# A change to a kernel

A Trainium2 kernel in raw Bass. Each change is traced through the code before it is run; then its result is given, and at the end why.

## The inputs

From the reference program:

~~~python
D_MODEL = 1024
BATCH = 1
SEQ = 512
DEPTH = 2
DEC_BATCH = 1
DEC_SEQ = 32
PAST_LEN = 128
CHUNK = 64
HEAD_DIM = 64
A_HEADS = 4
A_PREV_CHUNKS = 8
A_BAND = A_PREV_CHUNKS * CHUNK
A_REL_CLIP = 128
B_HEADS = 8
B_NOPE = 64
B_ROPE = 32
B_V = 64
B_Q_RANK = 384
B_KV_RANK = 256
ROPE_THETA = 10000.0
MLA_SCALE = (B_NOPE + B_ROPE) ** -0.5
Q_BLOCK = 128
C_HEADS = 4
C_KV_HEADS = 2
C_GROUP = C_HEADS // C_KV_HEADS
C_WINDOW = 128
C_BAND = (C_WINDOW // CHUNK) * CHUNK
T5_BUCKETS = 32
T5_MAX_DIST = 128
A_WIDTH = A_HEADS * HEAD_DIM
B_WIDTH = B_HEADS * B_V
C_WIDTH = C_HEADS * HEAD_DIM
MIX_WIDTH = A_WIDTH + B_WIDTH + C_WIDTH
IN_SIZES = (A_WIDTH, A_WIDTH, A_WIDTH, B_Q_RANK, B_KV_RANK, B_ROPE, C_WIDTH, C_KV_HEADS * HEAD_DIM, C_KV_HEADS * HEAD_DIM)
IN_WIDTH = sum(IN_SIZES)
IN_OFFSETS = tuple(int(o) for o in np.cumsum(IN_SIZES)[:-1])
FFN_HIDDEN = 2816
FFN_RESIDUAL = 0.5
EPS = 1e-6
NEG = -1e30
F32 = jnp.float32
kernel_name = 'hybrid_streaming_encoder_step'
~~~

The reference program's inputs, by name, type and shape:

~~~text
x_prompt: float32 [1, 512, 1024]
x_sample: float32 [1, 32, 1024]
cache_a_k: float32 [2, 1, 128, 4, 64]
cache_a_v: float32 [2, 1, 128, 4, 64]
cache_b_ckv: float32 [2, 1, 128, 256]
cache_b_krope: float32 [2, 1, 128, 32]
cache_c_k: float32 [2, 1, 128, 2, 64]
cache_c_v: float32 [2, 1, 128, 2, 64]
ffn1_norm: float32 [2, 1024]
ffn1_w_gu: float32 [2, 1024, 5632]
ffn1_w_down: float32 [2, 2816, 1024]
mix_norm: float32 [2, 1024]
w_in: float32 [2, 1024, 1952]
a_rel_bias: float32 [2, 257, 4]
b_q_norm: float32 [2, 384]
b_kv_norm: float32 [2, 256]
b_w_uq: float32 [2, 384, 8, 96]
b_w_uk: float32 [2, 256, 8, 64]
b_w_uv: float32 [2, 256, 8, 64]
c_sinks: float32 [2, 4]
t5_bias: float32 [32, 4]
w_out: float32 [2, 1024, 1024]
ffn2_norm: float32 [2, 1024]
ffn2_w_gu: float32 [2, 1024, 5632]
ffn2_w_down: float32 [2, 2816, 1024]
final_norm: float32 [1024]
~~~

## The kernel

This version passes the check below. Parts that the changes do not touch are left out, as marked.

~~~python
import math
from contextlib import ExitStack
import numpy as np
import concourse.bass as bass
from concourse import mybir
DEPTH, D, F = 2, 1024, 2816
SEQ, SAMPLE, PAST = 512, 32, 128
T = SEQ + SAMPLE
TK = T + PAST
HALF = T // 2
KHALF = TK // 2
P = 128
KD = D // P
# ... lines 14 to 20 left out
KQ, KKV = RQ // P, RKV // P
# ... lines 22 to 26 left out
PHASES = 2
PAIR_N = NH // PHASES
BLOCK = 4 * P
ORDER = [k for i in range(KD // 2) for k in (i, KD // 2 + i)]
# ... lines 31 to 34 left out
RAW, PAIRS, LEAD = 4, 4, 2
# ... lines 36 to 45 left out
DOWN_PAIR = (2, 1, 0, 3)
# ... lines 47 to 115 left out
FREED = {unit: used_before(unit) for unit in MADE}
USED_FIRST = 2 - min(FREED.values())
# ... lines 118 to 145 left out
def pair_index(p, n):
    return p * PAIR_N + n
W_CQ, W_CKV, W_KR, W_AV, W_CV, W_AK, W_AQ, W_CQC, W_CK = 0, 3, 5, 6, 8, 9, 11, 13, 15
G_MIX, G_FFN2, G_NEXT, G_Q, G_KV, GAINS = 0, KD, 2 * KD, 3 * KD, 3 * KD + KQ, 3 * KD + KQ + KKV
# ... lines 150 to 168 left out
TR_LAG, PV_LAG = 4, 6
# ... lines 170 to 197 left out
EXTRA_AT = (list(range(1, 1 + FIRST_OUT)) + list(range(FIRST_B + 7, FIRST_B + 7 + 2 * (len(EXTRA_OUT) - AT_END), 2))
# ... lines 199 to 205 left out
X_BANK, O_BANKS = 3, (6, 7)
# ... lines 207 to 218 left out
def key_range(n):
    t, g, _ = ITEMS[n]
    first = max(0, t - 1) if g == "C" else 0
# ... lines 222 to 231 left out
def encoder_program(nc, x_in, w_stream, w_mla, gains_in, first_gain, tables_in, bias_in, consts_in,
# ... lines 233 to 236 left out
    with ExitStack() as ctx:
        def sb(name, shape, dt=f32, stack=ctx):
            return stack.enter_context(nc.sbuf_tensor(name, shape, dt))
        def sem(name):
            return ctx.enter_context(nc.semaphore(name))
# ... lines 242 to 249 left out
        with ExitStack() as a:
            rstd = sb("rstd", [P, T], f32, a)
            gate = sb("gate", [P, T], f32, a)
            up = sb("up", [P, T], f32, a)
# ... lines 254 to 262 left out
        gains = sb("gains", [P, GAINS])
        gain0 = sb("gain0", [P, KD])
# ... lines 265 to 270 left out
            xg_lo = sb("xg_lo", [P, KD, T], f32r, a)
        with ExitStack() as a:
            q_place = sb("q_place", [P, 2, KD, T], f32, a)
        sb("place_of_xg", [P, 2 * KD * T])
# ... lines 275 to 280 stand in the diff
            sb("place_of_hidden", [P, 2 * PAIR_N * T], f32, a)
            t_hi = sb("t_hi", [P, 4, KD // 2, HALF], f32r, a)
            with ExitStack() as e:
                t_sum = sb("t_sum", [P, 4, KD // 2, HALF], f32, e)
            with ExitStack() as e:
                t_lo = sb("t_lo", [P, 4, KD // 2, HALF], f32r, e)
# ... lines 287 to 341 left out
        X_OF, Y_OF, Z_OF = (0, 2), (1, 3), (6, 7)
# ... lines 343 to 348 left out
        chunk_used = sem("chunk_used")
        result_read = sem("result_read")
# ... lines 351 to 353 left out
        xg_hi_set, xg_set = sem("xg_hi_set"), sem("xg_set")
        sq_one, sq_sum = sem("sq_one"), sem("sq_sum")
        norm_summed = sem("norm_summed")
        rms_set, rstd_set = sem("rms_set"), sem("rstd_set")
        sums_made = sem("sums_made")
        s1_copied, p5_copied, u2_copied = sem("s1_copied"), sem("p5_copied"), sem("u2_copied")
        c11_read, c12_read, c21_read, c22_read = sem("c11_read"), sem("c12_read"), sem("c21_read"), sem("c22_read")
        gate_scaled, gate_silu, h_made = sem("gate_scaled"), sem("gate_silu"), sem("h_made")
# ... lines 362 to 368 stand in the diff
        zq_gained = sem("zq_gained")
        rope_part = sem("rope_part")
        latent_rstd, latent_set = sem("latent_rstd"), sem("latent_set")
        tab_set = sem("tab_set")
# ... lines 373 to 398 left out
        EARLY = 5
        TABLES = 7 * 16
        PL = {zq_hi_set: 1, zq_set: KQ, uq_hi_set: BH, uq_set: BH, output_done: KD // 2, lo_split: UNITS, hi_split: UNITS, chunk_used: UNITS, result_read: JOBS, xg_hi_set: 3 * KD,
              xg_set: 3 * KD, sq_one: 3 * (KD - 1), sq_sum: 3 * KD, norm_summed: NORMS, rms_set: NORMS, rstd_set: NORMS,
# ... lines 403 to 409 stand in the diff
              input_free: KD // 2 - 1, biased: bias_steps(NI), prep_done: PREPS, prep_act: PREPS,
              extra_done: extras_signalled(len(EXTRA) - 1), extra_act: extras_read(len(EXTRA) - 1, False),
              extra_dve: extras_read(len(EXTRA) - 1, True), stores: 4 * 16,
# ... lines 413 to 420 stand in the diff
        def alone(eng):
            eng.wait_ge(const_loaded, 16)
        N_UP1, N_WIN, N_UP2 = 0, 1, 2
        SUMS = ("S1", "S2", "S4", "S3")
        def sum_count(p, n, role):
            return 4 * pair_index(p, n) + SUMS.index(role) + 1
        def tile_count(norm, k):
            return norm * KD + 1 - KD + (k if norm == N_UP2 else ORDER.index(k))
        def t_count(which, kk):
            return (KD // 2) * (which - 1) + kk + 1
        block = ctx.enter_context(nc.Block())
        @block.sync
        def _(sp):
            sp.dma_start(raw[0][:, :], w_stream[0]).then_inc(raw_loaded[0], 16)
            for j in range(1, KD, 2):
                sp.dma_start(x[:, ORDER[j], :], x_in[:, ORDER[j], :]).then_inc(x_loaded[ORDER[j]], 16)
# ... lines 437 to 450 left out
        def _(act):
            def make_hi(l, unit, i=0, lap=0):
                hi, _, total = weights(unit)
                if unit[0] == "up" and unit[3][0] == "S":
                    act.wait_ge(sums_made, nth(sums_made, l, i * 8 + (lap * PL[sums_made] + sum_count(*unit[1:]))))
                    from_ = total
                else:
                    c = chunk_of(unit)[0]
                    act.wait_ge(raw_loaded[c % RAW], l * (16 * CHUNKS // RAW) + (i * 16 + (lap * (16 * CHUNKS // RAW) + (c // RAW + 1) * 16)))
                    from_ = raw_of(unit)
                act.wait_ge(chunk_used, nth(chunk_used, l, i * LOOP_UNITS + (lap * UNITS + FREED[unit])))
                nc.scalar.activation(hi, from_, ACT.Copy).then_inc(hi_split, 1)
            def root(l, k):
                act.wait_ge(norm_summed, nth(norm_summed, l, k + 1))
                nc.scalar.activation(halves(rstd[:, :]), pair(3 if k == N_WIN else SUM_PAIR), ACT.Sqrt, bias=epsb[:, 0:1],
# ... lines 466 to 479 stand in the diff
                if j % 2 == 0:
# ... lines 481 to 488 stand in the diff
                if n > 0:
                    act.wait_ge(c11_read, nth(c11_read, l, i * 2 + g))
                nc.scalar.activation(s1[:, :], banks[:, X_OF[n % 2], 0:HALF], ACT.Copy).then_inc(s1_copied, 1)
            def copy_p5(l, p, n, i):
                g = pair_index(p, n)
                act.wait_ge(chunk_used, nth(chunk_used, l, i * LOOP_UNITS + (USED_AT[("up", p, n, "S1")] + 1)))
                if n > 0:
                    act.wait_ge(c22_read, nth(c22_read, l, i * 2 + g))
                nc.scalar.activation(p5[:, :], banks[:, Y_OF[n % 2], 0:HALF], ACT.Copy).then_inc(p5_copied, 1)
            def copy_u2(l, p, n, i):
                g = pair_index(p, n)
                act.wait_ge(chunk_used, nth(chunk_used, l, i * LOOP_UNITS + (USED_AT[("up", p, n, "S2")] + 1)))
                if n > 0:
                    act.wait_ge(c12_read, nth(c12_read, l, i * 2 + g))
                nc.scalar.activation(u2[:, :], banks[:, X_OF[n % 2], 0:HALF], ACT.Copy).then_inc(u2_copied, 1)
            def silu(l, p, n, i):
                act.wait_ge(gate_scaled, nth(gate_scaled, l, i * 4 + (2 * pair_index(p, n) + 2)))
                if n > 0:
                    act.wait_ge(c21_read, nth(c21_read, l, i * 2 + pair_index(p, n)))
                nc.scalar.activation(gate[:, 0:HALF], banks[:, Z_OF[n % 2], 0:HALF], ACT.Silu)
                nc.scalar.activation(banks[:, Y_OF[n % 2], 0:HALF], banks[:, Y_OF[n % 2], 0:HALF], ACT.Silu).then_inc(gate_silu, 1)
            def hidden_hi(l, p, n, i, tile):
                act.wait_ge(h_made, nth(h_made, l, i * 2 + (pair_index(p, n) + 1)))
# ... lines 512 to 514 left out
            def up_begin(l, p):
                copy_s1(l, p, 0, 0)
                make_hi(l, ("up", p, 0, "S3"))
                copy_p5(l, p, 0, 0)
                make_hi(l, ("up", p, 1, "A11"))
# ... lines 520 to 527 stand in the diff
                more = n + 2 < PAIR_N
# ... lines 529 to 534 stand in the diff
                make_hi(l, ("up", p, n + 1, "A22"), i)
                hidden_hi(l, p, n, i, n if tile is None else tile)
                make_hi(l, ("up", p, n + 2, "A12") if more else ("down", p, 1), i)
                if more:
                    make_hi(l, ("up", p, n + 2, "S1"), i)
                copy_u2(l, p, n + 1, i)
                if more:
                    make_hi(l, ("up", p, n + 2, "S2"), i)
            def down(l, p):
                make_hi(l, ("down", p, 2))
# ... lines 545 to 547 left out
                for u in range(DOWN_UNITS):
                    for unit in made_after(p, u):
                        make_hi(l, unit, lap=int(p == 2 * PHASES - 1 and unit[0] == "up"))
                    j = job_ended(u)
                    if p % PHASES == 1 and j is not None:
                        g = (G_NEXT if p >= PHASES else G_MIX) + ORDER[j]
# ... lines 554 to 560 stand in the diff
                    up_begin(l, p)
                    up_cycle(l, p, 0)
                    with act.Fori(0, LOOP_TIMES) as i:
                        for n in range(LOOP_FIRST, LOOP_FIRST + 2):
                            up_cycle(l, p, n, i, bass.ds(i * 2 + n, 1))
                    up_cycle(l, p, PAIR_N - 2)
# ... lines 567 to 569 left out
            def prep_result(l, slot):
# ... lines 571 to 573 left out
                if kind == "kv_sum":
                    nc.scalar.activation(halves(gate[:, :]), pair(slot), ACT.Sqrt, bias=epsb[:, 0:1], scale=1.0 / RKV).then_inc(prep_act, 1)
                elif kind == "q_sum":
                    nc.scalar.activation(halves(up[:, :]), pair(slot), ACT.Sqrt, bias=epsb[:, 0:1], scale=1.0 / RQ).then_inc(prep_act, 1)
# ... lines 578 to 613 left out
            def items(l):
                for n in range(NI + LAGS):
# ... lines 616 to 634 left out
                    if 0 <= m < NI and group_end(m) is not None:
# ... lines 636 to 638 left out
                        nc.scalar.activation(part, bank, ACT.Copy).then_inc(o_hi_set, 1)
            act.dma_start(gain0[:, :], first_gain).then_inc(gain_loaded, 16)
            for j in range(0, KD, 2):
                act.dma_start(x[:, ORDER[j], :], x_in[:, ORDER[j], :]).then_inc(x_loaded[ORDER[j]], 16)
            act.dma_start(consts[:, :], consts_in).then_inc(const_loaded, 16)
            first = first_five(0)
            make_hi(0, first[0])
            act.wait_ge(gain_loaded, 16)
# ... lines 647 to 658 stand in the diff
            act.wait_ge(eps_set, 1)
            with act.Fori(0, DEPTH) as l:
                act.wait_ge(xg_set, nth(xg_set, l, 0))
                act.dma_start(gains[:, :], gains_in[l]).then_inc(gains_loaded, 16)
                ffn(l, 0)
                root(l, N_WIN)
                act.wait_ge(chunk_used, nth(chunk_used, l, USED_AT[("win", 0)]))
# ... lines 666 to 691 left out
                act.wait_ge(result_read, nth(result_read, l, J_OUT))
# ... lines 693 to 696 left out
                nc.scalar.activation(zq_hi[:, :, :], zq[:, :, :], ACT.Copy).then_inc(zq_hi_set, 1)
# ... lines 698 to 700 left out
                for j in range(KD):
                    m, g = ORDER[j], G_FFN2 + ORDER[j]
                    act.wait_ge(result_read, nth(result_read, l, J_OUT + j + 1))
                    if m < KD // 2:
                        gained_hi(m, gains[:, g:g + 1])
                    if j == KD - 1:
                        for f in range(KD // 2, KD - 1):
# ... lines 708 to 714 stand in the diff
                    elif j == 3:
                        make_hi(l, first_five(PHASES)[0])
                    elif j == 5:
                        for unit in first_five(PHASES)[1:]:
                            make_hi(l, unit)
                ffn(l, 1)
            act.wait_ge(norm_summed, DEPTH * NORMS + 1)
            nc.scalar.activation(halves(rstd[:, :]), pair(0), ACT.Sqrt, bias=epsb[:, 0:1], scale=1.0 / D).then_inc(rms_set, 1)
            act.wait_ge(sq_sum, (DEPTH * NORMS) * KD + INIT[sq_sum])
            act.wait_ge(xg_set, (DEPTH * NORMS + 1) * KD)
            for m in LATE_Y:
                nc.scalar.activation(x[:, m, :], x[:, m, :], ACT.Copy, scale=gains[:, G_NEXT + m:G_NEXT + m + 1]).then_inc(y_gained, 1)
# ... lines 727 to 733 left out
        def _(pool):
# ... lines 735 to 755 left out
                    done = nc.gpsimd.tensor_tensor(total, weights(("up", p, n, "S1"))[2], a11, ALU.subtract)
                elif role == "S4":
                    done = nc.gpsimd.tensor_tensor(total, a12, weights(("up", p, n, "S2"))[2], ALU.subtract)
# ... lines 759 to 778 left out
            def norm(l, k, job, sums_of=None):
                pool.wait_ge(norm_summed, nth(norm_summed, l, k + 1))
                for j in range(KD):
# ... lines 782 to 784 left out
                    if sums_of is not None and j in (3, 5):
                        p, lap = sums_of, int(sums_of == 0)
# ... lines 787 to 826 left out
        def _(dve):
            def make_lo(l, unit, i=0, lap=0):
                hi, lo, total = weights(unit)
                sums = unit[0] == "up" and unit[3][0] == "S"
                from_ = total if sums else raw_of(unit)
                dve.wait_ge(hi_split, nth(hi_split, l, i * LOOP_UNITS + (lap * UNITS + MADE_AT[unit] + 1)))
                if sums and unit[3] in ("S1", "S2"):
                    count = sum_count(*unit[1:]) + 1
                    dve.wait_ge(sums_made, nth(sums_made, l, i * 8 + (lap * PL[sums_made] + count)))
                nc.vector.scalar_tensor_tensor(lo, from_, 1.0, hi.bitcast(f32), ALU.mult, ALU.subtract).then_inc(lo_split, 1)
            def gained_lo(m, column):
                nc.vector.scalar_tensor_tensor(xg_lo[:, m, :], x[:, m, :], column, xg_hi[:, m, :].bitcast(f32),
                                               ALU.mult, ALU.subtract).then_inc(xg_set, 1)
            def reciprocal_root(l, k):
                dve.wait_ge(rms_set, nth(rms_set, l, k + 1))
# ... lines 842 to 870 stand in the diff
                                        ALU.mult).then_inc(gate_scaled, 1)
            def read_c11(l, p, n, i):
                g, bank = pair_index(p, n), Z_OF[n % 2]
# ... lines 874 to 885 stand in the diff
                dve.wait_ge(p5_copied, nth(p5_copied, l, i * 2 + (g + 1)))
                if n > 0:
                    dve.wait_ge(h_made, nth(h_made, l, i * 2 + g))
                nc.vector.tensor_tensor(up[:, HALF:T], banks[:, X_OF[n % 2], 0:HALF], p5[:, :], ALU.add).then_inc(c22_read, 1)
            def make_hidden(l, p, n, i):
                g, z, y = pair_index(p, n), Z_OF[n % 2], Y_OF[n % 2]
                dve.wait_ge(chunk_used, nth(chunk_used, l, i * LOOP_UNITS + (USED_AT[("up", p, n, "A22")] + 1)))
                dve.wait_ge(gate_silu, nth(gate_silu, l, i * 2 + (g + 1)))
                nc.vector.tensor_tensor(banks[:, z, 0:HALF], banks[:, X_OF[n % 2], 0:HALF], gate[:, 0:HALF], ALU.mult).then_inc(c21_read, 1)
                dve.wait_ge(c22_read, nth(c22_read, l, i * 2 + (g + 1)))
                nc.vector.tensor_tensor(banks[:, y, 0:HALF], up[:, HALF:T], banks[:, y, 0:HALF], ALU.mult).then_inc(h_made, 1)
            def hidden_lo(l, p, n, i, tile):
                dve.wait_ge(h_hi_set, nth(h_hi_set, l, i * 2 + (pair_index(p, n) + 1)))
                for half, bank in ((0, Z_OF[n % 2]), (1, Y_OF[n % 2])):
                    columns = slice(half * HALF, (half + 1) * HALF)
                    done = nc.vector.tensor_tensor(h_lo[:, tile, columns], as_tile(banks[:, bank, 0:HALF], tile),
                                                   h_hi[:, tile, columns].bitcast(f32), ALU.subtract)
                done.then_inc(h_set, 1)
            def up_begin(l, p):
                make_lo(l, ("up", p, 0, "S3"))
                make_lo(l, ("up", p, 1, "A11"))
# ... lines 907 to 918 stand in the diff
                else:
                    make_lo(l, ("down", p, 2))
                read_c22(l, p, n, i)
                if n + 1 < PAIR_N:
                    make_lo(l, ("up", p, n + 1, "S3"), i)
# ... lines 924 to 933 stand in the diff
                if more:
                    make_lo(l, ("up", p, n + 2, "S1"), i)
            def down(l, p):
                for u in range(DOWN_UNITS):
                    for unit in made_after(p, u):
                        make_lo(l, unit, lap=int(p == 2 * PHASES - 1 and unit[0] == "up"))
# ... lines 940 to 943 left out
                    dve.wait_ge(chunk_used, nth(chunk_used, l, USED_AT[("down", p, u)] + 1))
                    product = pair(DOWN_PAIR[j % PAIRS])
                    nc.vector.scalar_tensor_tensor(product, product, 0.5, halves(rstd[:, :]), ALU.mult, ALU.mult).then_inc(down_scaled, 1)
                    dve.wait_ge(down_scaled, nth(down_scaled, l, p * KD + j + 1))
                    nc.vector.tensor_tensor(halves(x[:, m, :]), product, halves(x[:, m, :]), ALU.add).then_inc(result_read, 1)
                    if p % PHASES == 0:
                        continue
                    dve.wait_ge(result_read, nth(result_read, l, phase_job(p, j) + 1))
                    dve.wait_ge(xg_hi_set, nth(xg_hi_set, l, (N_UP2 if p >= PHASES else N_UP1) * KD + j + 1))
# ... lines 953 to 959 stand in the diff
                    up_begin(l, p)
                    up_cycle(l, p, 0)
                    with dve.Fori(0, LOOP_TIMES) as i:
                        for n in range(LOOP_FIRST, LOOP_FIRST + 2):
                            up_cycle(l, p, n, i, bass.ds(i * 2 + n, 1))
# ... lines 965 to 967 left out
            def output_gained_lo(l, m):
                dve.wait_ge(xg_hi_set, nth(xg_hi_set, l, N_WIN * KD + m + 1))
                gained_lo(m, gains[:, G_FFN2 + m:G_FFN2 + m + 1])
            def extra_result(l, e):
                kind, k, half = EXTRA[e]
                columns = slice(half * HALF, (half + 1) * HALF)
                if ends_chunk(e):
                    dve.wait_ge(chunk_used, nth(chunk_used, l, USED_AT[("out", (e - FIRST_OUT) // PER_CHUNK)] + 1))
# ... lines 976 to 1019 left out
            def items(l):
                for n in range(NI + LAGS):
# ... lines 1022 to 1041 left out
                    if 0 <= m < NI and group_end(m) is not None:
# ... lines 1043 to 1046 left out
                        nc.vector.tensor_tensor(part, bank, hi_part.bitcast(f32), ALU.subtract).then_inc(o_set, 1)
            nc.vector.memset(epsb[:, :], EPS).then_inc(eps_set, 1)
            dve.sem_inc(result_read, PAIRS)
            first = first_five(0)
            make_lo(0, first[0])
# ... lines 1052 to 1063 stand in the diff
                if m > EARLY + 1:
                    dve.wait_ge(late_sq, 2 * (m - EARLY) - 1)
                nc.vector.tensor_tensor(place, x[:, m, :], x[:, m, :], ALU.mult).then_inc(late_sq, 1)
                if m > EARLY:
                    dve.wait_ge(late_sq, 2 * (m - EARLY))
                    nc.vector.tensor_tensor(early[:, 0, :], early[:, 0, :], early[:, 1, :], ALU.add).then_inc(late_sq, 1)
            with dve.Fori(0, DEPTH) as l:
                ffn(l, 0)
                reciprocal_root(l, N_WIN)
                for slot, (kind, c) in enumerate(WIN_SLOTS):
                    if kind == "kv_sum":
                        dve.wait_ge(prep_act, nth(prep_act, l, preps_until(slot)))
                        nc.vector.reciprocal(gate[:, :], gate[:, :]).then_inc(latent_rstd, 1)
# ... lines 1077 to 1091 left out
                    if c in range(W_AQ, W_AQ + 2) or c in range(W_CQC, W_CQC + 2):
                        place = aq[:, c - W_AQ, :] if c < W_CQC else cq[:, c - W_CQC, :]
                        nc.vector.scalar_tensor_tensor(halves(place), pair(slot), QK_SCALE, halves(rstd[:, :]), ALU.mult, ALU.mult).then_inc(result_read, 1)
                        continue
                    place = (zq[:, c - W_CQ, :] if c < W_CKV else ckv[:, c - W_CKV, 0:T] if c < W_KR else kr[:, 0:T] if c < W_AV
                             else vt[:, c - W_AV, :] if c < W_AK else ak[:, c - W_AK, 0:T] if c < W_AQ else ck[:, 0:T])
                    nc.vector.tensor_tensor(halves(place), pair(slot), halves(rstd[:, :]), ALU.mult).then_inc(result_read, 1)
                    if c == W_KR:
                        dve.wait_ge(tables_loaded, nth(tables_loaded, l, TABLES))
                        dve.wait_ge(result_read, nth(result_read, l, J_WIN + c + 1))
                        nc.vector.scalar_tensor_tensor(kr[:, 0:T], kr[:, 0:T], 1.0, tab[:, :], ALU.mult, ALU.mult).then_inc(rope_part, 1)
                items(l)
                for j in range(KD):
                    m = ORDER[j]
                    if j % 2 == 1:
                        dve.wait_ge(chunk_used, nth(chunk_used, l, USED_AT[("out", OUT_CHUNKS // 2 + j // 2)] + 1))
                    else:
                        dve.wait_ge(output_done, nth(output_done, l, j // 2 + 1))
                    nc.vector.scalar_tensor_tensor(halves(x[:, m, :]), pair(j), 1.0, halves(x[:, m, :]), ALU.mult, ALU.add).then_inc(result_read, 1)
                    dve.wait_ge(result_read, nth(result_read, l, J_OUT + j + 1))
                    if m < KD // 2:
                        output_gained_lo(l, m)
# ... lines 1114 to 1120 stand in the diff
                    elif j == 3:
                        make_lo(l, first_five(PHASES)[0])
                    elif j == 5:
                        for unit in first_five(PHASES)[1:]:
                            make_lo(l, unit)
# ... lines 1126 to 1129 left out
            for m in range(KD):
                if m not in LATE_Y:
                    nc.vector.scalar_tensor_tensor(x[:, m, :], x[:, m, :], gains[:, G_NEXT + m:G_NEXT + m + 1], rstd[:, :],
                                                   ALU.mult, ALU.mult).then_inc(y_set[m], 1)
        @block.tensor
        def _(pe):
# ... lines 1136 to 1154 left out
            def product(l, p, n, role, bank, hi, lo, fresh, i=0, ready=None):
                unit = ("up", p, n, role)
                made(l, unit, i)
                unit_hi, unit_lo, _ = weights(unit)
                for k in range(KD // 2):
                    if ready is not None:
                        pe.wait_ge(ready[0], nth(ready[0], l, ready[1](k)))
                    wk = slice(k * P, (k + 1) * P)
                    for step, (w, v) in enumerate(((unit_hi, hi), (unit_hi, lo), (unit_lo, hi))):
                        done = mm(banks[:, bank, 0:HALF], w[:, wk], v[k], start=fresh and k == 0 and step == 0,
                                  stop=k == KD // 2 - 1 and step == 2, skip_group_check=True)
                done.then_inc(chunk_used, 1)
            def b_of(row, half):
                return [[part[:, row * (KD // 2) + k, half * HALF:(half + 1) * HALF] for k in range(KD // 2)] for part in (xg_hi, xg_lo)]
            def t_of(t):
                return [[part[:, t - 1, k, :] for k in range(KD // 2)] for part in (t_hi, t_lo)]
            def p1(l, p, n, i=0, ready=None):
                if n >= 2:
                    pe.wait_ge(c21_read, nth(c21_read, l, i * 2 + (pair_index(p, n - 2) + 1)))
                product(l, p, n, "A11", X_OF[n % 2], *b_of(0, 0), True, i, ready)
            def p5(l, p, n, i=0, ready=None):
                if n >= 2:
                    pe.wait_ge(h_set, nth(h_set, l, i * 2 + (pair_index(p, n - 2) + 1)))
                product(l, p, n, "S1", Y_OF[n % 2], *t_of(1), True, i, ready)
            def p2(l, p, n, i=0, ready=None):
                if n >= 2:
                    pe.wait_ge(h_set, nth(h_set, l, i * 2 + (pair_index(p, n - 2) + 1)))
                product(l, p, n, "A12", Z_OF[n % 2], *b_of(1, 0), True, i, ready)
            def p3(l, p, n, i=0):
                pe.wait_ge(p5_copied, nth(p5_copied, l, i * 2 + (pair_index(p, n) + 1)))
                product(l, p, n, "S4", Y_OF[n % 2], *b_of(1, 1), False, i)
# ... lines 1186 to 1194 stand in the diff
            def sum_of(acc, job):
                for half in range(2):
                    done = mm(banks[:, 2 * (job % PAIRS) + half, 0:HALF], ones, acc[:, half * HALF:(half + 1) * HALF], start=True, stop=True)
                return done
            def first_win_jobs(l):
                pe.wait_ge(result_read, nth(result_read, l, J_WIN - 1))
                win_job(l, 0, 0, N_WIN)
                pe.wait_ge(sq_sum, nth(sq_sum, l, N_WIN * KD))
                pe.wait_ge(result_read, nth(result_read, l, J_WIN))
# ... lines 1204 to 1207 left out
                win_job(l, 3, 3)
            def up_begin(l, p):
                which, phase = divmod(p, PHASES)
                ready = [None] * 4
# ... lines 1212 to 1233 stand in the diff
                p3(l, p, n + 1, i)
                p6(l, p, n + 1, i)
            def down_unit(l, p, u):
                j, part = DOWN_ORDER[u]
                last = pair_index(p, PAIR_N - 1)
                if part == 0:
                    if j >= PAIRS:
                        pe.wait_ge(result_read, nth(result_read, l, phase_job(p, j - PAIRS) + 1))
                    elif j == 0 and p % PHASES == 0:
                        pe.wait_ge(rms_set, nth(rms_set, l, (N_UP2 if p >= PHASES else N_UP1) + 1))
# ... lines 1244 to 1292 left out
            def extra_product(l, e):
# ... lines 1294 to 1298 left out
                before = last_extra(bank, e)
# ... lines 1300 to 1357 left out
            def scores(l, n):
                t, g, h = ITEMS[n]
                bank = S_BANKS[n % S_RING]
                if t < QT:
                    first, w = key_range(n)
# ... lines 1363 to 1405 left out
            def free_place(l, n):
# ... lines 1407 to 1409 left out
                if place_in_group(n) == 0:
                    if g >= 2:
                        pe.wait_ge(o_set, nth(o_set, l, g - 2 + 1))
                    before = last_extra(O_BANKS[g % 2], sum(1 for at in EXTRA_AT if at <= n + PV_LAG))
# ... lines 1414 to 1416 left out
            def place(n, i, columns):
# ... lines 1418 to 1505 left out
def kernel(**inputs):
# ... lines 1507 to 1509 left out
    def stream():
# ... lines 1511 to 1514 left out
        for l in range(DEPTH):
# ... lines 1516 to 1535 left out
            first = chunk_of(("win", 0))[0]
# ... lines 1537 to 1540 left out
            for start, rows, order in ((0, np.concatenate([w[:b0], w_c], 0), list(range(KD))), (OUT_CHUNKS // 2, w[b0:c0], ORDER)):
                tiles = rows.reshape(KD // 2, P, KD, P)[:, :, order].reshape(KD // 2, P, KD // 2, 2, P).transpose(2, 1, 3, 0, 4)
                first = chunk_of(("out", start))[0]
# ... lines 1544 to 1554 left out
    def gains():
# ... lines 1556 to 1634 left out
~~~

## The check

Each version is built for the chip and then run in the instruction-level simulator with its race detector on. The run must end, and the outputs must be finite and agree with the reference within bounds. A version can fail by a data race, a semaphore race, a deadlock, NaN or inf, wrong values, a read of memory that it has not written, or a refusal by the build. The simulator fills memory that was never written with NaN and refuses most reads of bytes that still belong to an earlier tile. The race detector takes semaphore waits and drains, with what follows from them, as order. Queue order serves between TensorE's matmuls and transposes, except in the row-tile case below; on another engine it does not order a compute instruction's write after an earlier compute instruction's read, whatever the distance. It also counts as data races, when nothing orders them, two engines on one PSUM bank and 32-partition quadrant, reads included; two matmuls from different row tiles of one tiling mode into one bank and quadrant; and two Pool instructions in which different Q7 cores both read or both write the same 16 partitions, the cores being counted from each operand's start partition. A wait on an engine's compute instruction covers its earlier compute instructions. Most reads of SBUF or PSUM bytes last written under another tensor's name are refused, padding included.

## Change 1, to the kernel above

~~~diff
--- before.py
+++ after.py
@@ -275,6 +275,7 @@
         with ExitStack() as a:
             with ExitStack() as e:
                 early = sb("early", [P, 2, T], f32, e)
+                b_first = sb("b_first", [P, KD // 2, T], f32, e)
             with ExitStack() as e:
                 h_hi = sb("h_hi", [P, PAIR_N, T], f32r, e)
                 h_lo = sb("h_lo", [P, PAIR_N, T], f32r, e)
@@ -362,7 +363,7 @@
         down_scaled = sem("down_scaled")
         b_set, t1_made, t1_hi_set, t1_set = sem("b_set"), sem("t1_made"), sem("t1_hi_set"), sem("t1_set")
         t3_made, t2_made, t4_made = sem("t3_made"), sem("t2_made"), sem("t4_made")
-        t_hi_set, t_set = sem("t_hi_set"), sem("t_set")
+        t2_hi_set, t2_set, t34_hi_set, t34_set = sem("t2_hi_set"), sem("t2_set"), sem("t34_hi_set"), sem("t34_set")
         h_hi_set, h_set = sem("h_hi_set"), sem("h_set")
         gains_loaded, tables_loaded, mla_loaded = sem("gains_loaded"), sem("tables_loaded"), sem("mla_loaded")
         zsq_one, zsq_sum = sem("zsq_one"), sem("zsq_sum")
@@ -403,7 +404,7 @@
               gate_silu: PAIR_COUNT, h_hi_set: PAIR_COUNT, down_scaled: 2 * PHASES * KD, h_set: PAIR_COUNT,
               sums_made: 4 * PAIR_COUNT, s1_copied: PAIR_COUNT, p5_copied: PAIR_COUNT, u2_copied: PAIR_COUNT, c11_read: PAIR_COUNT,
               c12_read: PAIR_COUNT, c21_read: PAIR_COUNT, c22_read: PAIR_COUNT, gate_scaled: 2 * PAIR_COUNT, h_made: PAIR_COUNT,
-              b_set: 2 * KD, t1_made: KD, t1_hi_set: KD, t1_set: KD, t3_made: KD, t2_made: KD, t4_made: KD, t_hi_set: KD, t_set: KD,
+              b_set: KD, t1_made: KD, t1_hi_set: KD, t1_set: KD, t3_made: KD, t2_made: KD, t4_made: KD, t2_hi_set: KD, t2_set: KD, t34_hi_set: KD, t34_set: KD,
               gains_loaded: 16,
               tables_loaded: TABLES, mla_loaded: 32, zsq_one: KQ + KKV - 2, zsq_sum: KQ + KKV, zq_gained: KQ,
               rope_part: 1, latent_rstd: 2, latent_set: KKV, tab_set: 1, keys_set: BH, values_stored: 32,
@@ -413,8 +414,8 @@
               scored: NI, max_set: NI, probs_set: NI, sum_inv: NI, normed: NI, transposed: NI,
               copied_act: copies(NI - 1, False), copied_dve: copies(NI - 1, True), head_done: NI,
               o_hi_set: GROUPS, o_set: GROUPS}
-        INIT = {b_set: KD, t1_made: KD // 2, t1_hi_set: KD // 2, t1_set: KD // 2, t3_made: KD // 2, t2_made: KD // 2, t4_made: KD // 2,
-                t_hi_set: KD // 2, t_set: KD // 2, chunk_used: USED_FIRST, result_read: PAIRS, xg_hi_set: KD, xg_set: KD,
+        INIT = {b_set: KD // 2, t1_made: KD // 2, t1_hi_set: KD // 2, t1_set: KD // 2, t3_made: KD // 2, t2_made: KD // 2, t4_made: KD // 2,
+                t2_hi_set: KD // 2, t2_set: KD // 2, t34_hi_set: KD // 2, t34_set: KD // 2, chunk_used: USED_FIRST, result_read: PAIRS, xg_hi_set: KD, xg_set: KD,
                 sq_one: EARLY - 1, sq_sum: EARLY + 1}
         def nth(s, l, k):
             return l * PL[s] + (k + INIT.get(s, 0))
@@ -466,14 +467,11 @@
                                      scale=1.0 / D).then_inc(rms_set, 1)
             def gained_hi(m, column):
                 nc.scalar.activation(xg_hi[:, m, :], x[:, m, :], ACT.Copy, scale=column).then_inc(xg_hi_set, 1)
-            def token_sums_b(l, which, j, column, lap=0):
-                before = t_count(which, j // 2) - 1 + lap * KD
-                if j >= 2 and j % 2 == 0:
-                    act.wait_ge(t2_made, nth(t2_made, l, before))
-                elif j >= 2:
-                    act.wait_ge(t4_made, nth(t4_made, l, before))
-                place = up if j % 2 else gate
-                nc.scalar.activation(place[:, :], x[:, ORDER[j], :], ACT.Copy, scale=column).then_inc(b_set, 1)
+            def token_sums_b(l, which, kk, column, lap=0):
+                if kk >= 2:
+                    act.wait_ge(t2_made, nth(t2_made, l, t_count(which, kk - 2) + lap * KD))
+                place = up if kk % 2 else gate
+                nc.scalar.activation(place[:, :], x[:, kk, :], ACT.Copy, scale=column).then_inc(b_set, 1)
             def token_sums_hi(l, which, j, lap=0):
                 kk = j // 2
                 count = t_count(which, kk) + lap * KD
@@ -481,8 +479,10 @@
                     act.wait_ge(t1_made, nth(t1_made, l, count))
                     nc.scalar.activation(t_hi[:, 0, kk, :], t_sum[:, 0, kk, :], ACT.Copy).then_inc(t1_hi_set, 1)
                 else:
+                    act.wait_ge(t2_made, nth(t2_made, l, count))
+                    nc.scalar.activation(t_hi[:, 1, kk, :], t_sum[:, 1, kk, :], ACT.Copy).then_inc(t2_hi_set, 1)
                     act.wait_ge(t4_made, nth(t4_made, l, count))
-                    nc.scalar.activation(t_hi[:, 1:4, kk, :], t_sum[:, 1:4, kk, :], ACT.Copy).then_inc(t_hi_set, 1)
+                    nc.scalar.activation(t_hi[:, 2:4, kk, :], t_sum[:, 2:4, kk, :], ACT.Copy).then_inc(t34_hi_set, 1)
             def copy_s1(l, p, n, i):
                 g = pair_index(p, n)
                 act.wait_ge(chunk_used, nth(chunk_used, l, i * LOOP_UNITS + (USED_AT[("up", p, n, "A11")] + 1)))
@@ -520,8 +520,6 @@
                 make_hi(l, ("up", p, 0, "A22"))
                 make_hi(l, ("up", p, 1, "A12"))
                 make_hi(l, ("up", p, 1, "S1"))
-                if p % PHASES == 0:
-                    root(l, N_UP2 if p >= PHASES else N_UP1)
                 copy_u2(l, p, 0, 0)
                 make_hi(l, ("up", p, 1, "S2"))
             def up_cycle(l, p, n, i=0, tile=None):
@@ -529,6 +527,8 @@
                 copy_s1(l, p, n + 1, i)
                 make_hi(l, ("up", p, n + 1, "S4"), i)
                 make_hi(l, ("up", p, n + 1, "S3"), i)
+                if n == 0 and p % PHASES == 0:
+                    root(l, N_UP2 if p >= PHASES else N_UP1)
                 silu(l, p, n, i)
                 copy_p5(l, p, n + 1, i)
                 make_hi(l, ("up", p, n + 2, "A11") if more else ("down", p, 0), i)
@@ -554,7 +554,8 @@
                         act.wait_ge(result_read, nth(result_read, l, phase_job(p, j) + 1))
                         gained_hi(ORDER[j], gains[:, g:g + 1])
                         if p >= PHASES:
-                            token_sums_b(l, 0, j, gains[:, g:g + 1], 1)
+                            if j % 2 == 0:
+                                token_sums_b(l, 0, j // 2, gains[:, g:g + 1], 1)
                             token_sums_hi(l, 0, j, 1)
             def ffn(l, which):
                 for p in range(PHASES * which, PHASES * which + PHASES):
@@ -647,12 +648,18 @@
             for m in ORDER:
                 act.wait_ge(x_loaded[m], 16)
                 gained_hi(m, gain0[:, m:m + 1])
+                if m < KD // 2:
+                    nc.scalar.activation(b_first[:, m, :], x[:, m, :], ACT.Copy, scale=gain0[:, m:m + 1]).then_inc(b_set, 1)
+            act.wait_ge(t1_made, KD // 2)
+            nc.scalar.activation(t_hi[:, 0, :, :], t_sum[:, 0, :, :], ACT.Copy).then_inc(t1_hi_set, KD // 2)
             make_hi(0, first[1])
-            for j in range(KD):
-                token_sums_b(0, 0, j, gain0[:, ORDER[j]:ORDER[j] + 1])
-                token_sums_hi(0, 0, j)
-                if j in (1, 3, 5):
-                    make_hi(0, first[2 + j // 2])
+            make_hi(0, first[2])
+            act.wait_ge(t2_made, KD // 2)
+            nc.scalar.activation(t_hi[:, 1, :, :], t_sum[:, 1, :, :], ACT.Copy).then_inc(t2_hi_set, KD // 2)
+            make_hi(0, first[3])
+            make_hi(0, first[4])
+            act.wait_ge(t4_made, KD // 2)
+            nc.scalar.activation(t_hi[:, 2:4, :, :], t_sum[:, 2:4, :, :], ACT.Copy).then_inc(t34_hi_set, KD // 2)
             for dst, old in rolls:
                 act.dma_start(dst, old).then_inc(rolled, 16)
             act.wait_ge(const_loaded, 16)
@@ -708,7 +715,8 @@
                             act.wait_ge(input_free, nth(input_free, l, f + 1 - KD // 2))
                             gained_hi(f, gains[:, G_FFN2 + f:G_FFN2 + f + 1])
                         gained_hi(m, gains[:, g:g + 1])
-                    token_sums_b(l, 1, j, gains[:, g:g + 1])
+                    if j % 2 == 0:
+                        token_sums_b(l, 1, j // 2, gains[:, g:g + 1])
                     token_sums_hi(l, 1, j)
                     if j == 1:
                         make_hi(l, ("out", OUT_CHUNKS - 1))
@@ -842,29 +850,35 @@
                 nc.vector.reciprocal(rstd[:, :], rstd[:, :]).then_inc(rstd_set, 1)
                 alone(dve)
                 dve.wait_ge(rstd_set, nth(rstd_set, l, k + 1))
-            def token_sums(l, which, j, lap=0):
+            def token_sums(l, which, j, column, lap=0):
                 kk = j // 2
-                count, bs = t_count(which, kk) + lap * KD, KD * (which - 1) + j + 1 + lap * 2 * KD
-                dve.wait_ge(b_set, nth(b_set, l, bs))
+                count = t_count(which, kk) + lap * KD
                 lower, upper = slice(0, HALF), slice(HALF, T)
+                b, other = up if kk % 2 else gate, x[:, KD // 2 + kk, :]
                 if j % 2 == 0:
-                    nc.vector.tensor_tensor(t_sum[:, 0, kk, :], gate[:, upper], gate[:, lower], ALU.subtract).then_inc(t1_made, 1)
+                    dve.wait_ge(b_set, nth(b_set, l, count))
+                    nc.vector.tensor_tensor(t_sum[:, 0, kk, :], b[:, upper], b[:, lower], ALU.subtract).then_inc(t1_made, 1)
                     return
-                nc.vector.tensor_tensor(t_sum[:, 2, kk, :], up[:, upper], gate[:, upper], ALU.subtract).then_inc(t3_made, 1)
+                nc.vector.scalar_tensor_tensor(t_sum[:, 2, kk, :], other[:, upper], column, b[:, upper], ALU.mult, ALU.subtract).then_inc(t3_made, 1)
                 dve.wait_ge(t3_made, nth(t3_made, l, count))
-                nc.vector.tensor_tensor(t_sum[:, 1, kk, :], t_sum[:, 2, kk, :], gate[:, lower], ALU.add).then_inc(t2_made, 1)
+                nc.vector.tensor_tensor(t_sum[:, 1, kk, :], t_sum[:, 2, kk, :], b[:, lower], ALU.add).then_inc(t2_made, 1)
                 dve.wait_ge(t2_made, nth(t2_made, l, count))
-                nc.vector.tensor_tensor(t_sum[:, 3, kk, :], up[:, lower], t_sum[:, 1, kk, :], ALU.subtract).then_inc(t4_made, 1)
+                nc.vector.scalar_tensor_tensor(t_sum[:, 3, kk, :], other[:, lower], column, t_sum[:, 1, kk, :], ALU.mult, ALU.subtract).then_inc(t4_made, 1)
+            def sums_lo(ts, kk, done, by):
+                nc.vector.scalar_tensor_tensor(t_lo[:, ts, kk, :], t_sum[:, ts, kk, :], 1.0, t_hi[:, ts, kk, :].bitcast(f32),
+                                               ALU.mult, ALU.subtract).then_inc(done, by)
             def token_sums_lo(l, which, j, lap=0):
                 kk = j // 2
                 count = t_count(which, kk) + lap * KD
                 if j % 2 == 0:
                     dve.wait_ge(t1_hi_set, nth(t1_hi_set, l, count))
-                    place, done = (slice(None), 0, kk, slice(None)), t1_set
+                    sums_lo(0, kk, t1_set, 1)
                 else:
-                    dve.wait_ge(t_hi_set, nth(t_hi_set, l, count))
-                    place, done = (slice(None), slice(1, 4), kk, slice(None)), t_set
-                nc.vector.scalar_tensor_tensor(t_lo[place], t_sum[place], 1.0, t_hi[place].bitcast(f32), ALU.mult, ALU.subtract).then_inc(done, 1)
+                    dve.wait_ge(t4_made, nth(t4_made, l, count))
+                    dve.wait_ge(t2_hi_set, nth(t2_hi_set, l, count))
+                    sums_lo(1, kk, t2_set, 1)
+                    dve.wait_ge(t34_hi_set, nth(t34_hi_set, l, count))
+                    sums_lo(slice(2, 4), kk, t34_set, 1)
             def scale_gate(l, bank, half, count):
                 dve.wait_ge(*count)
                 nc.vector.tensor_tensor(banks[:, bank, 0:HALF], banks[:, bank, 0:HALF], rstd[:, half * HALF:(half + 1) * HALF],
@@ -874,12 +888,18 @@
                 dve.wait_ge(chunk_used, nth(chunk_used, l, i * LOOP_UNITS + (USED_AT[("up", p, n, "A12")] + 1)))
                 dve.wait_ge(s1_copied, nth(s1_copied, l, i * 2 + (g + 1)))
                 nc.vector.tensor_tensor(banks[:, bank, 0:HALF], banks[:, bank, 0:HALF], s1[:, :], ALU.add).then_inc(c11_read, 1)
-                scale_gate(l, bank, 0, (c11_read, nth(c11_read, l, i * 2 + (g + 1))))
             def read_c12(l, p, n, i):
                 g, bank = pair_index(p, n), Y_OF[n % 2]
                 dve.wait_ge(u2_copied, nth(u2_copied, l, i * 2 + (g + 1)))
                 nc.vector.tensor_tensor(banks[:, bank, 0:HALF], banks[:, bank, 0:HALF], u2[:, :], ALU.add).then_inc(c12_read, 1)
-                scale_gate(l, bank, 1, (c12_read, nth(c12_read, l, i * 2 + (g + 1))))
+            def scale_c11(l, p, n, i):
+                scale_gate(l, Z_OF[n % 2], 0, (c11_read, nth(c11_read, l, i * 2 + (pair_index(p, n) + 1))))
+            def scale_c12(l, p, n, i):
+                scale_gate(l, Y_OF[n % 2], 1, (c12_read, nth(c12_read, l, i * 2 + (pair_index(p, n) + 1))))
+            def norm_and_scale(l, p):
+                reciprocal_root(l, N_UP2 if p >= PHASES else N_UP1)
+                scale_c11(l, p, 0, 0)
+                scale_c12(l, p, 0, 0)
             def read_c22(l, p, n, i):
                 g = pair_index(p, n)
                 dve.wait_ge(chunk_used, nth(chunk_used, l, i * LOOP_UNITS + (USED_AT[("up", p, n, "S3")] + 1)))
@@ -907,12 +927,15 @@
                 make_lo(l, ("up", p, 0, "A22"))
                 make_lo(l, ("up", p, 1, "A12"))
                 make_lo(l, ("up", p, 1, "S1"))
-                if p % PHASES == 0:
-                    reciprocal_root(l, N_UP2 if p >= PHASES else N_UP1)
                 read_c11(l, p, 0, 0)
+                if p % PHASES == 1:
+                    scale_c11(l, p, 0, 0)
             def up_cycle(l, p, n, i=0, tile=None):
                 more = n + 2 < PAIR_N
+                late = n == 0 and p % PHASES == 0
                 read_c12(l, p, n, i)
+                if not late:
+                    scale_c12(l, p, n, i)
                 if n + 1 < PAIR_N:
                     make_lo(l, ("up", p, n + 1, "S2"), i)
                     make_lo(l, ("up", p, n + 1, "S4"), i)
@@ -924,10 +947,13 @@
                     make_lo(l, ("up", p, n + 2, "A11") if more else ("down", p, 0), i)
                 else:
                     make_lo(l, ("down", p, 3))
+                if late:
+                    norm_and_scale(l, p)
                 make_hidden(l, p, n, i)
                 if n + 1 < PAIR_N:
                     make_lo(l, ("up", p, n + 1, "A22"), i)
                     read_c11(l, p, n + 1, i)
+                    scale_c11(l, p, n + 1, i)
                 hidden_lo(l, p, n, i, n if tile is None else tile)
                 if n + 1 < PAIR_N:
                     make_lo(l, ("up", p, n + 2, "A12") if more else ("down", p, 1), i)
@@ -953,7 +979,7 @@
                     g = (G_NEXT if p >= PHASES else G_MIX) + m
                     gained_lo(m, gains[:, g:g + 1])
                     if p >= PHASES:
-                        token_sums(l, 0, j, 1)
+                        token_sums(l, 0, j, gains[:, g:g + 1], 1)
                         token_sums_lo(l, 0, j, 1)
             def ffn(l, which):
                 for p in range(PHASES * which, PHASES * which + PHASES):
@@ -1052,12 +1078,31 @@
             for j, m in enumerate(ORDER):
                 dve.wait_ge(xg_hi_set, j + 1)
                 gained_lo(m, gain0[:, m:m + 1])
+            every = slice(0, KD // 2)
+            dve.wait_ge(b_set, KD // 2)
+            nc.vector.tensor_tensor(t_sum[:, 0, :, :], b_first[:, :, HALF:T], b_first[:, :, 0:HALF], ALU.subtract).then_inc(t1_made, KD // 2)
+            for kk in range(KD // 2):
+                k = KD // 2 + kk
+                nc.vector.scalar_tensor_tensor(t_sum[:, 2, kk, :], x[:, k, HALF:T], gain0[:, k:k + 1], b_first[:, kk, HALF:T],
+                                               ALU.mult, ALU.subtract).then_inc(t3_made, 1)
+            dve.wait_ge(t1_hi_set, KD // 2)
+            sums_lo(0, every, t1_set, KD // 2)
+            dve.wait_ge(t3_made, KD // 2)
+            nc.vector.tensor_tensor(t_sum[:, 1, :, :], t_sum[:, 2, :, :], b_first[:, :, 0:HALF], ALU.add).then_inc(t2_made, KD // 2)
             make_lo(0, first[1])
-            for j in range(KD):
-                token_sums(0, 0, j)
-                token_sums_lo(0, 0, j)
-                if j in (1, 3, 5):
-                    make_lo(0, first[2 + j // 2])
+            make_lo(0, first[2])
+            dve.wait_ge(t2_made, KD // 2)
+            for kk in range(KD // 2):
+                k = KD // 2 + kk
+                nc.vector.scalar_tensor_tensor(t_sum[:, 3, kk, :], x[:, k, 0:HALF], gain0[:, k:k + 1], t_sum[:, 1, kk, :],
+                                               ALU.mult, ALU.subtract).then_inc(t4_made, 1)
+            dve.wait_ge(t4_made, KD // 2)
+            dve.wait_ge(t2_hi_set, KD // 2)
+            sums_lo(1, every, t2_set, KD // 2)
+            make_lo(0, first[3])
+            make_lo(0, first[4])
+            dve.wait_ge(t34_hi_set, KD // 2)
+            sums_lo(slice(2, 4), every, t34_set, KD // 2)
             for m in range(EARLY, KD):
                 dve.wait_ge(x_loaded[m], 16)
                 place = early[:, int(m > EARLY), :]
@@ -1114,7 +1159,7 @@
                     if j == KD - 1:
                         for f in range(KD // 2, KD):
                             output_gained_lo(l, f)
-                    token_sums(l, 1, j)
+                    token_sums(l, 1, j, gains[:, G_FFN2 + m:G_FFN2 + m + 1])
                     token_sums_lo(l, 1, j)
                     if j == 1:
                         make_lo(l, ("out", OUT_CHUNKS - 1))
@@ -1186,9 +1231,9 @@
             def p6(l, p, n, i=0, ready=None):
                 pe.wait_ge(s1_copied, nth(s1_copied, l, i * 2 + (pair_index(p, n) + 1)))
                 product(l, p, n, "S2", X_OF[n % 2], *t_of(2), False, i, ready)
-            def p7(l, p, n, i=0):
+            def p7(l, p, n, i=0, ready=None):
                 pe.wait_ge(u2_copied, nth(u2_copied, l, i * 2 + (pair_index(p, n) + 1)))
-                product(l, p, n, "S3", X_OF[n % 2], *t_of(3), False, i)
+                product(l, p, n, "S3", X_OF[n % 2], *t_of(3), False, i, ready)
             def p4(l, p, n, i=0):
                 pe.wait_ge(c22_read, nth(c22_read, l, i * 2 + (pair_index(p, n) + 1)))
                 product(l, p, n, "A22", X_OF[n % 2], *t_of(4), False, i)
@@ -1212,22 +1257,24 @@
                 if phase == 0:
                     norm = N_UP2 if which else N_UP1
                     ready = [(xg_set, lambda k: tile_count(norm, k)), (t1_set, lambda k: t_count(which, k)),
-                             (xg_set, lambda k: tile_count(norm, KD // 2 + k)), (t_set, lambda k: t_count(which, k))]
+                             (xg_set, lambda k: tile_count(norm, KD // 2 + k)), (t2_set, lambda k: t_count(which, k))]
                 pe.wait_ge(result_read, nth(result_read, l, phase_job(p, 0) - 1))
                 p1(l, p, 0, ready=ready[0])
                 p5(l, p, 0, ready=ready[1])
                 pe.wait_ge(result_read, nth(result_read, l, phase_job(p, 0)))
                 p2(l, p, 0, ready=ready[2])
                 p3(l, p, 0)
-                if phase == 0:
+                p6(l, p, 0, ready=ready[3])
+            def up_cycle(l, p, n, i=0):
+                which, phase = divmod(p, PHASES)
+                late = n == 0 and phase == 0
+                p1(l, p, n + 1, i)
+                p7(l, p, n, i, (t34_set, lambda k: t_count(which, k)) if late else None)
+                if late:
                     if which == 0:
                         pe.wait_ge(const_loaded, 16)
-                    pe.wait_ge(sq_sum, nth(sq_sum, l, norm * KD))
+                    pe.wait_ge(sq_sum, nth(sq_sum, l, (N_UP2 if which else N_UP1) * KD))
                     sum_of(sqacc, SUM_PAIR).then_inc(norm_summed, 1)
-                p6(l, p, 0, ready=ready[3])
-            def up_cycle(l, p, n, i=0):
-                p1(l, p, n + 1, i)
-                p7(l, p, n, i)
                 p5(l, p, n + 1, i)
                 p4(l, p, n, i)
                 p2(l, p, n + 1, i)
~~~

### Trace

1. Hunks in diff order.
 - Allocation: `b_first` [P, 4, T] f32 goes beside `early`, under `h_hi`/`h_lo`.
 - Semaphores: `t_hi_set`, `t_set` become `t2_hi_set`, `t2_set`, `t34_hi_set`, `t34_set`; `b_set` has PL 8, INIT 4.
 - ACT `token_sums_b` runs per kk into `gate`/`up`; `token_sums_hi` splits tile 1 from tiles 2:4.
 - ACT `root` moves from `up_begin` to `up_cycle` n == 0; in the down code and output loop `token_sums_b` runs only for even j. The prologue is batched, with increments of 4.
 - DVE `token_sums` reads `x` times `column`; `sums_lo` is new. `scale_c11`, `scale_c12` and `norm_and_scale` are separate, and the last runs late in `up_cycle` n == 0 of even p. The prologue is batched.
 - PE: p6 waits `t2_set`, p7 waits `t34_set`; `sum_of(sqacc, SUM_PAIR)` moves after p7.

2. Space and names for `b_first`. It takes 4*544*4 = 8704 bytes; with `early` (4352) that is 13056. `place_of_hidden` reserves 2*PAIR_N*T words; F/P = 22 tiles over two phases suggests PAIR_N = 11, so 47872 bytes. ACT writes `b_first` before DVE's `dve.wait_ge(b_set, KD // 2)`. `h_hi` is first written after ACT waits `h_made`, a DVE increment later than every `b_first` read. No fault here.

3. Counts. `t_count(0, kk)` = kk-3, plus INIT 4, gives 1..4 for the prologue; which = 1 gives 5..8; the lap adds 8 and gives 9..12. `b_set` gains 4 in the prologue and 8 a layer, and matches. The batched `then_inc(..., KD // 2)` reaches 4 at once, which meets PE waits of 1..4. The Trainium skill's overview says that compute semaphores increment by 1, so an increment of 4 on a compute instruction is a small doubt; no printed line shows a refusal.

4. Do `t_lo` writes destroy `t_sum` too early? They share bytes. T4 reads `t_sum[:, 1]`; `sums_lo(1, ...)` follows `dve.wait_ge(t4_made, ...)` and the `t2_hi_set` wait. Tiles 2:4 follow `t34_hi_set`, which ACT raises after its `t4_made` wait and copy. Tile 0 follows `t1_hi_set`. All are ordered.

5. Can ACT overwrite `gate` while it is being read? For kk = 2 it waits `t2_made` of kk = 0. T1 and T3 come earlier on DVE and are covered; T4 no longer reads `b`. Closed by that wait.

6. DVE now reads `x` and `gains` after `gained_lo`, while the gains DMA waits only `xg_set`. Could the DMA overtake T4 of j = 7? ACT has already passed `act.wait_ge(t4_made, ...)` in `token_sums_hi` for j = 7 by then. The same wait stands before the `LATE_Y` writes of `x`.

7. Prologue progress. ACT does 8 `gained_hi` and 4 `b_first`, then waits `t1_made` 4. DVE gets `b_set` 4 and makes T1 and T3. ACT gives `t1_hi_set`, then units 1 and 2, then waits `t2_made`. DVE makes T2 before `make_lo(0, first[1])`, so ACT proceeds with t2_hi and units 3 and 4. DVE makes T4, `sums_lo(1)` and units 3 and 4; ACT waits `t4_made`, already raised. This part runs through.

8. PSUM for the moved sum. `SUM_PAIR` is left out, but PE waits `rms_set` before down job 0, whose pair is `DOWN_PAIR[0]` = 2, banks 4 and 5. The up products use 0, 1, 2, 3, 6, 7. Pair 2 fits the moved position and PE needs nothing from `root` to reach it.

9. First trip of the up phase, p = 0, on ACT. Prologue: five units. `up_begin`: S3(0), A11(1), A22(0), A12(1), S1(1), S2(1), which makes 11. `up_cycle` n = 0: `copy_s1` for n = 1, S4(1), S3(1), now 13 units. Then `root` waits `norm_summed`, which PE raises after p7(0). Then `silu(l, p, 0)` waits `gate_scaled` at 2*0+2 = 2. Only after it come `copy_p5` and `make_hi(l, ("up", p, n + 2, "A11") ...)`, the 14th unit.

10. Same trip on DVE. `up_begin` ends with `read_c11`; `scale_c11` is skipped, since `p % PHASES == 1` is false. `up_cycle` n = 0: `late` is true, so `scale_c12` is skipped. Next come `make_lo` for S2(1) and S4(1), then `read_c22` and `make_lo` for S3(1). All their hi parts lie among the 13. The next line is `make_lo(l, ("up", p, n + 2, "A11") if more else ("down", p, 0), i)`, with `if late: norm_and_scale(l, p)` only after it.

11. Does that `make_lo` stop? It waits `hi_split` at `MADE_AT[unit] + 1`, which is 14 for A11(2); `hi_split` has no INIT entry and only `make_hi` raises it, by 1. ACT has given 13 and stands in `silu` on `gate_scaled` 2. `gate_scaled` is raised only by `scale_gate`, through `scale_c11` and `scale_c12`, both inside `norm_and_scale` for this trip. So DVE waits for ACT's 14th unit, and ACT waits for DVE's two scalings.

12. Could another engine open the cycle? PE and Pool raise neither `hi_split` nor `gate_scaled`. PE passes p1(1), p7(0), the sum, p5(1), p4(0) and p2(1), then stops at p3(1) on `p5_copied`, behind the same `silu`. Before the change both scalings came with `read_c11` and `read_c12`, ahead of this `make_lo`, so the old order had no such cycle.

13. Other moved places. For p = 1, and for n > 0, the scalings directly follow the reads, so no cycle arises there. p = 2 has the same cycle but is never reached. The `rstd` write moves later; its previous readers are further behind.

14. Weighing. The `then_inc` of 4 is a doubt without a printed refusal. The circular wait in the first `up_cycle` of p = 0 holds on every schedule, and no race or bad value was found before it. The forecast is a hang.

Verdict before the run: it deadlocks (chance of passing: 3 in 100).

### Result

The version deadlocked.

~~~text
DeadlockException: Deadlock detected!
simulate(): machine quiescent with 8 timeline(s) still parked — deadlock:
  Core 0: ACT waits for DVE, DVE waits for ACT.
  The program has branches, so an instruction said to be still to come may never run.
  Core 0: ACT is stuck at I-1557 (Activation, kernel.py:508): gate_scaled (Sem135) is 0 and must be >= 2. DVE I-6185 (TensorTensor, kernel.py:884) would add 1, but comes 4 instructions after I-6175, where DVE is stuck; 39 more instructions would add to it.
  Core 0: DVE is stuck at I-6175 (TensorScalarPtr, kernel.py:844): hi_split (Sem104) is 13 and must be >= 14. ACT I-1485 (Activation, kernel.py:463) adds 1 on each pass of its loop, and ACT is stuck in that loop at I-1557; 227 more instructions would add to it.
  Core 0: SP is stuck at I-17343 (FusedRegOps, just before kernel.py:446): lo_split (Sem105) is 13 and must be >= 15. DVE I-6121 (TensorScalarPtr, kernel.py:844) adds 1 on each pass of its loop, and DVE is stuck in that loop at I-6175; 227 more instructions would add to it.
  Core 0: PE is stuck at I-9871 (RegisterAlu, just before kernel.py:1209): p5_copied (Sem129) is 1 and must be >= 2. ACT I-1489 (Activation, kernel.py:497) adds 1 on each pass of its loop, and ACT is stuck in that loop at I-1557; 19 more instructions would add to it.
  Core 0: PL is stuck at I-4696 (RegisterAlu, just before kernel.py:766): chunk_used (Sem106) is 21 and must be >= 22. PE I-9682 
~~~

## Trying a fix

Steps 9 to 11 found this fault: ACT's `silu` wants `gate_scaled` 2 and has 0, while DVE's A11(2) `make_lo` wants `hi_split` 14 and has 13. A repair must run `norm_and_scale` before that `make_lo`; its root needs only what precedes `silu`.

~~~diff
--- before.py
+++ after.py
@@ -945,9 +945,9 @@
                 if n + 1 < PAIR_N:
                     make_lo(l, ("up", p, n + 1, "S3"), i)
+                    if late:
+                        norm_and_scale(l, p)
                     make_lo(l, ("up", p, n + 2, "A11") if more else ("down", p, 0), i)
                 else:
                     make_lo(l, ("down", p, 3))
-                if late:
-                    norm_and_scale(l, p)
                 make_hidden(l, p, n, i)
                 if n + 1 < PAIR_N:
~~~

With 13 units split, PE finishes p7(0) and the sum, ACT runs `root`, and DVE raises `gate_scaled` to 2 before it needs unit 14. ACT then passes `silu` and makes A11(2). The same line serves p = 2. Counts and space stay as they were, and each scaling still follows its read. What the deadlock may have hidden is a race over `rstd`, `gate` or the left-out Pool code; no printed line points to one. Chance of passing: 87 in 100.

The patched version passed the check.

The pass confirms that the patch cures the cycle (the patched version was not run on a chip). It keeps the late sum and root, but gives up splitting A11(2) on DVE before the wait for the root. "A repair must run `norm_and_scale` before that `make_lo`" is too strong: moving ACT's late `silu` below the `make_hi` of A11(2) would break the cycle too, by the printed waits (the lines of `used_before`, which gives `FREED`, are left out).

## Why change 1 failed

The rule comes from the code: each engine's stream is in order, so no schedule helps once each needed increment lies behind the other engine's blocked wait. Before the change both scalings came with `read_c11` and `read_c12`, ahead of the A11 `make_lo`, and that order protected these lines. The Trainium skill's PSUM page calls the ScalarE and VectorE queues strict FIFO, so a chip would hang too (not run).

The trace in hindsight. The forecast of a hang was right. Steps 9 to 11 decided it, and their count of 5 prologue units, 6 in `up_begin` and 2 in `up_cycle` holds. Step 12 placed PE at `p5_copied`, as reported.

The doubt in step 3 about `then_inc(..., KD // 2)` is settled for the build and simulator only, because the patched version keeps those increments and passed; for a chip it stays open. The cycle that step 13 names for p = 2 goes with the same patch, since `late` holds there too. Step 2 inferred PAIR_N = 11 and step 8 relied on `SUM_PAIR`, whose lines are left out; the verdict rests on neither.

To carry over. When a producer's instructions are moved later in one engine's stream, list every wait they now stand behind, and check that no other engine must first pass a wait on those same instructions, directly or through further engines, before it gives the increment needed. Count the semaphores on the special first trip, where the order differs from the loop's.
